# A change to a kernel

A Trainium2 kernel in Tile. Each change is traced through the code before it is run; then its result is given, and at the end why.

## The inputs

From the reference program:

~~~python
D_MODEL = 2048
BATCH = 1
SEQ = 256
DEPTH = 2
DEC_BATCH = 8
DEC_SEQ = 1
PAST_LEN = 1024
PAGE_SIZE = 128
MIX_WIDTH = D_MODEL
N_MEM = 256
MEM_HEADS = 4
MEM_HD = 128
MEM_Q_DIM = MEM_HEADS * MEM_HD
WINDOW = 128
SWA_HD = 64
SWA_Q_HEADS = (MIX_WIDTH - MEM_Q_DIM) // SWA_HD
SWA_KV_HEADS = 4
SWA_GROUP = SWA_Q_HEADS // SWA_KV_HEADS
SWA_Q_DIM = SWA_Q_HEADS * SWA_HD
SWA_KV_DIM = SWA_KV_HEADS * SWA_HD
N_BUCKETS = 32
MAX_DISTANCE = WINDOW
HG_DK = 128
HG_DV = 128
HG_HEADS = (MIX_WIDTH - MEM_Q_DIM) // HG_DV
HG_K_DIM = HG_HEADS * HG_DK
HG_V_DIM = HG_HEADS * HG_DV
HG_CHUNK = 64
N_SWA_LAYERS = (DEPTH + 1) // 2
N_HG_LAYERS = DEPTH // 2
SWA_SPLITS = (SWA_Q_DIM, SWA_KV_DIM, SWA_KV_DIM, MEM_Q_DIM, MIX_WIDTH)
HG_SPLITS = (HG_K_DIM, HG_K_DIM, HG_V_DIM, MEM_Q_DIM, MIX_WIDTH)
DEEPNORM_ALPHA = (2.0 * DEPTH) ** 0.25
DEEPNORM_BETA = (8.0 * DEPTH) ** -0.25
LN_EPS = 1e-5
RMS_EPS = 1e-6
kernel_name = 'swa_sink_hgrn2_memxattn_hybrid_step'
def setup_inputs(seed: int = 0) -> dict:
    key = jax.random.key(seed)
    ks = jax.random.split(key, 20)
    def nrm(k, shape, scale=1.0):
        return jax.random.normal(k, shape, jnp.float32) * scale
    win_buf = min(WINDOW, PAST_LEN)
    d_in = D_MODEL ** -0.5
    return {
        'x_prompt': nrm(ks[0], (BATCH, SEQ, D_MODEL)),
        'x_sample': nrm(ks[1], (DEC_BATCH, DEC_SEQ, D_MODEL)),
        'cache_mem_k': nrm(ks[2], (DEPTH, DEC_BATCH, N_MEM, MEM_HEADS, MEM_HD)),
        'cache_mem_v': nrm(ks[3], (DEPTH, DEC_BATCH, N_MEM, MEM_HEADS, MEM_HD)),
        'cache_swa_k': nrm(ks[4], (N_SWA_LAYERS, DEC_BATCH, win_buf, SWA_KV_HEADS, SWA_HD)),
        'cache_swa_v': nrm(ks[5], (N_SWA_LAYERS, DEC_BATCH, win_buf, SWA_KV_HEADS, SWA_HD)),
        'state_hgrn': nrm(ks[6], (N_HG_LAYERS, DEC_BATCH, HG_HEADS, HG_DK, HG_DV), 0.5),
        'mem_prompt': nrm(ks[7], (BATCH, N_MEM, D_MODEL)),
        'rel_bias': nrm(ks[8], (N_BUCKETS, SWA_Q_HEADS), 0.5),
        'swa_w_in': nrm(ks[9], (N_SWA_LAYERS, D_MODEL, sum(SWA_SPLITS)), d_in),
        'swa_sinks': nrm(ks[10], (N_SWA_LAYERS, SWA_Q_HEADS), 0.5),
        'hg_w_in': nrm(ks[11], (N_HG_LAYERS, D_MODEL, sum(HG_SPLITS)), d_in),
        'hg_lb_logits': nrm(ks[12], (DEPTH, HG_K_DIM)),
        'hg_norm_w': 1.0 + nrm(ks[13], (N_HG_LAYERS, HG_V_DIM), 0.02),
        'w_mem_k': nrm(ks[14], (DEPTH, D_MODEL, MEM_Q_DIM), d_in),
        'w_mem_v': nrm(ks[15], (DEPTH, D_MODEL, MEM_Q_DIM), d_in),
        'w_out': nrm(ks[16], (DEPTH, MIX_WIDTH, D_MODEL), DEEPNORM_BETA * MIX_WIDTH ** -0.5),
        'ln_w': 1.0 + nrm(ks[17], (DEPTH, D_MODEL), 0.02),
        'ln_b': nrm(ks[18], (DEPTH, D_MODEL), 0.02),
    }
def setup_inputs(seed=0):
    import zlib
    import numpy as np
    out = dict(_drawn_inputs(seed))
    spreads = {}
    factors = {'cache_mem_k': 4.951,
     'cache_mem_v': 3.771,
     'rel_bias': 3.549,
     'swa_sinks': 8.0,
     'hg_norm_w': 8.0}
    for name, (base, spread) in spreads.items():
        noise = np.random.default_rng([zlib.crc32(name.encode()), seed]).standard_normal(out[name].shape)
        drawn = base * np.exp(spread * noise) if base else spread * noise
        out[name] = jnp.asarray(drawn.astype(out[name].dtype))
    for name, factor in factors.items():
        out[name] = (out[name] * factor).astype(out[name].dtype)
    return out
~~~

## The kernel

This version passes the check below. Parts that the changes do not touch are left out, as marked.

~~~python
import math
from collections import deque
from contextlib import ExitStack
import numpy as np
import concourse.bass as bass
import concourse.tile as tile
from concourse import mybir
from concourse._compat import with_exitstack
F32 = mybir.dt.float32
F16 = mybir.dt.float16
I32 = mybir.dt.int32
AF = mybir.ActivationFunctionType
ALU = mybir.AluOpType
AX = mybir.AxisListType
P = 128
NC = 16
TP = 256
TS = 8
T = TP + TS
NQ = 12
LROW = P * 287 + 32
NM = 4
HD = 12
SW = 1024.0
SA = 8.0
SP = 1024.0
CP = 1.0 / (SW * SA)
CSWA = 0.125 / (SA * SA)
CMEM = (128.0 ** -0.5) / (SA * SA)
MASKED = -1.0e30
ALPHA = 4.0 ** 0.25
LN_EPS = 1e-5
RMS_EPS = 1e-6
LEVELS = (1, 2, 4, 8, 16, 32, 64)
NMASK = len(LEVELS) * 64
SM_LB = 0
SM_NORM = SM_LB + 2 * HD
SM_LNW = SM_NORM + HD
SM_LNB = SM_LNW + 2 * NC
SM_SINK = SM_LNB + 2 * NC
SM_N = SM_SINK + 26
class Stream:
    def __init__(self, nc, pool, nraw, nsplit):
        self.nc, self.pool = nc, pool
        self.nraw, self.nsplit = nraw, nsplit
        self.units = []
        self.raw = {}
        self.hl = {}
    def add(self, src, fn, scale=SW, pre=None, split=True):
        self.units.append((src, fn, scale, pre, split))
    def parts(self, i):
        n = 4 if i == 0 else 1
        w = 2048 // n
        return [slice(k * w, (k + 1) * w) for k in range(n)]
    def load(self, i):
        t = self.pool.tile([P, 2048], F32, tag="raw", name=f"raw{i}", bufs=self.nraw)
        for k, s in enumerate(self.parts(i)):
            self.nc.sync.dma_start(t[:, s], self.units[i][0][:, s])
            if i == 0:
                self.after_load(k)
        self.raw[i] = t
    def prep(self, i):
        _, _, scale, pre, split = self.units[i]
        raw = self.raw[i]
        if pre is not None:
            pre(raw)
        if not split:
            self.hl[i] = raw
            return
        hl = self.pool.tile([P, 2, 2048], F16, tag="hl", name=f"hl{i}", bufs=self.nsplit)
        for k, s in enumerate(self.parts(i)):
            if i == 0:
                self.before_split(k)
            self.nc.scalar.activation(hl[:, 0, s], raw[:, s], AF.Copy, scale=scale)
            self.nc.vector.scalar_tensor_tensor(
                hl[:, 1, s], raw[:, s], scale, hl[:, 0, s], op0=ALU.mult, op1=ALU.subtract
            )
        self.hl[i] = hl
    def run(self, pump):
        n = len(self.units)
        loaded = prepped = 0
        free = 0
        def loads():
            nonlocal loaded
            while loaded < n and loaded < free + self.nraw:
                self.load(loaded)
                loaded += 1
        loads()
        for i in range(n):
            while prepped < n and prepped < i + self.nsplit:
                self.prep(prepped)
                if self.units[prepped][4] and free == prepped:
                    free += 1
                prepped += 1
                loads()
            self.units[i][1](self.hl.pop(i))
            del self.raw[i]
            while free < prepped and (free <= i or self.units[free][4]):
                free += 1
            loads()
            pump(i)
@with_exitstack
def trunk_kernel(
    ctx: ExitStack,
    tc: tile.TileContext,
    xT: bass.AP,
    memT: bass.AP,
    w_in0: bass.AP,
    w_in1: bass.AP,
    w_mk: bass.AP,
    w_mv: bass.AP,
    w_o: bass.AP,
    c_mk: bass.AP,
    c_mv: bass.AP,
    c_sk: bass.AP,
    c_sv: bass.AP,
    state: bass.AP,
    small: bass.AP,
# ... lines 119 to 122 left out
    sel_d: bass.AP,
    y_o: bass.AP,
    mk_o: bass.AP,
    mv_o: bass.AP,
# ... lines 127 to 131 left out
    ss_o: bass.AP,
    dbg=None,
):
    nc = tc.nc
    mm = nc.tensor.matmul
    cp = ctx.enter_context(tc.tile_pool(name="cp", bufs=1))
    ps = ctx.enter_context(tc.tile_pool(name="ps", bufs=1, space=bass.MemoryType.PSUM))
    dp = ctx.enter_context(tc.tile_pool(name="dp", bufs=1, space=bass.MemoryType.DRAM))
    def bank(tag, bufs, name):
        return ps.tile([P, 512], F32, tag=tag, name=name, bufs=bufs)
    stream = Stream(nc, cp, 3, 3)
    xres = cp.tile([P, NC, T], F32, name="xres")
    small_t = cp.tile([P, SM_N], F32, name="small_t")
    nc.gpsimd.dma_start(small_t, small)
    ident = cp.tile([P, P], F32, name="ident")
    nc.gpsimd.dma_start(ident, ident_d)
    ident16 = cp.tile([P, P], F16, name="ident16")
    l0 = ExitStack()
    pm = l0.enter_context(tc.tile_pool(name="pm", bufs=1))
    rel_t = pm.tile([33, 24], F32, name="rel_t")
    nc.gpsimd.memset(rel_t[32:33], MASKED)
    nc.gpsimd.dma_start(rel_t[0:32], relb)
    oneh_t = pm.tile([33, 383 + P], F32, name="oneh_t")
    nc.scalar.dma_start(oneh_t, onehot_d)
    sinks_t = small_t[: TS * NQ, SM_SINK + 24 :]
    ones_ln = cp.tile([P, P], F32, name="ones_ln")
    nc.vector.memset(ones_ln, 1.0 / 2048.0)
    ones_rms = cp.tile([P, P], F32, name="ones_rms")
    nc.vector.memset(ones_rms, 1.0 / 128.0)
    eps_rms = cp.tile([P, 1], F32, name="eps_rms")
    nc.vector.memset(eps_rms, RMS_EPS)
    nsink = cp.tile([P, 24], F32, name="nsink")
    nsinks = pm.tile([TS * NQ, 2], F32, name="nsinks")
    lb = cp.tile([P, HD], F32, name="lb")
    hl_lb = cp.tile([P, 3, HD], F32, name="hl_lb")
    lbw = cp.tile([P, 4, HD], F32, name="lbw")
    l_t = pm.tile([24, 383], F32, name="l_t")
    l_d = dp.tile([24, LROW], F32, name="l_d")[:, :]
    bias_s = pm.tile([P, 2, NQ], F32, name="bias_s")
    def small_work():
        nc.vector.tensor_copy(ident16, ident)
        nc.vector.tensor_scalar_mul(nsink, small_t[:, SM_SINK : SM_SINK + 24], -1.0)
        nc.vector.tensor_scalar_mul(nsinks, sinks_t, -1.0)
        lg = small_t[:, SM_LB : SM_LB + 2 * HD].rearrange("p (l h) -> p l h", l=2)
        nc.vector.tensor_tensor(lbw[:, 0], lg[:, 0], lg[:, 1], op=ALU.max)
        for l in range(2):
            nc.vector.tensor_tensor(lbw[:, 1 + l], lg[:, l], lbw[:, 0], op=ALU.subtract)
        nc.scalar.activation(lbw[:, 1:3], lbw[:, 1:3], AF.Exp)
        nc.vector.tensor_tensor(lbw[:, 3], lbw[:, 1], lbw[:, 2], op=ALU.add)
        nc.vector.reciprocal(lbw[:, 0], lbw[:, 3])
        nc.vector.tensor_tensor(lbw[:, 1], lbw[:, 1], lbw[:, 0], op=ALU.mult)
        nc.vector.tensor_tensor(lbw[:, 2], lbw[:, 2], lbw[:, 0], op=ALU.mult)
        nc.vector.tensor_tensor(lbw[:, 3], lbw[:, 1], lbw[:, 2], op=ALU.add)
        nc.vector.tensor_tensor(lb, lbw[:, 3], lbw[:, 1], op=ALU.subtract)
        nc.vector.tensor_scalar(hl_lb[:, 0], lb, -0.5, 0.5, op0=ALU.mult, op1=ALU.add)
        nc.vector.tensor_scalar(hl_lb[:, 1], lb, 0.5, -0.5, op0=ALU.mult, op1=ALU.add)
        nc.vector.tensor_tensor(hl_lb[:, 2], lb, hl_lb[:, 0], op=ALU.add)
        lps = bank("sc", 2, "lps")
        mm(lps[:24, :383], rel_t, oneh_t[:, :383], start=True, stop=True)
        nc.vector.tensor_copy(l_t, lps[:24, :383])
        bps = bank("sc", 2, "bps")
        mm(bps[:, :24], oneh_t[:32, 383:], rel_t[:32], start=True, stop=True)
        nc.vector.tensor_copy(bias_s, bps[:, :24].rearrange("p (j a) -> p a j", a=2))
    def split_from(dst_hi, dst_lo, src, scale):
        nc.scalar.activation(dst_hi, src, AF.Copy, scale=scale)
        nc.vector.scalar_tensor_tensor(dst_lo, src, scale, dst_hi, op0=ALU.mult, op1=ALU.subtract)
    xhl = cp.tile([P, 2, NC, T], F16, name="xhl")
    mhl = pm.tile([P, 2, NC, TP], F16, name="mhl")
    mix = cp.tile([P, NC, T], F32, name="mix")
    bhl = cp.tile([P, 2, NC, T], F16, name="bhl")
    mqhl = cp.tile([P, 2, NM, T], F16, name="mqhl")
    mkhl = cp.tile([P, 2, NM, TP], F16, name="mkhl")
    mvhl = cp.tile([P, 2, 2, 512], F16, name="mvhl")
    def load_x(k):
        nc.sync.dma_start(xres[:, 4 * k : 4 * k + 4], xT[:, 4 * k : 4 * k + 4])
    def split_x(k):
        c = slice(4 * k, 4 * k + 4)
        split_from(xhl[:, 0, c], xhl[:, 1, c], xres[:, c], SA)
    stream.after_load, stream.before_split = load_x, split_x
    side = deque()
    def pump(n):
        for _ in range(n):
            while side:
                try:
                    next(side[0])
                    break
                except StopIteration:
                    side.popleft()
            if not side:
                return
    def drain():
        while side:
            for _ in side.popleft():
                pass
    def passes(out, lhs, rhs, start, stop):
        mm(out, lhs(0), rhs(0), start=start, stop=False)
        mm(out, lhs(0), rhs(1), start=False, stop=False)
        mm(out, lhs(1), rhs(0), start=False, stop=stop)
    def proj(hl, src, n, name):
        w = hl.rearrange("p s (c f) -> p s c f", c=NC)
        pt = bank("pj", 2, name)
        for c in range(NC):
            passes(pt[:, :n], lambda s: w[:, s, c], lambda s: src[:, s, c], c == 0, c == NC - 1)
        return pt[:, :n]
    p0 = l0.enter_context(tc.tile_pool(name="p0", bufs=1))
    qhl = p0.tile([P, 2, NQ, T], F16, name="qhl")
    kf = p0.tile([P, 2, T], F32, name="kf")
    khl = p0.tile([P, 2, 2, T], F16, name="khl")
    vf = p0.tile([P, 2, T], F32, name="vf")
    vhl = p0.tile([P, 2, 2, 256], F16, name="vhl")
    vsn = p0.tile([TS, 256], F32, name="vsn")
    tbias = {}
    def spread_bias(g):
        dst = bass.AP(tensor=l_d.tensor, offset=l_d.offset + g * 32 * 287, ap=[[LROW, 24], [288, 32], [1, 287]])
        src = l_t[:, 96 - 32 * g : 383 - 32 * g].unsqueeze(1).to_broadcast([24, 32, 287])
        nc.gpsimd.dma_start(dst, src)
    def load_bias(j):
        if j < NQ and j not in tbias:
            t = p0.tile([P, 2, 256], F32, tag="tb", name=f"tb{j}", bufs=2)
            src = bass.AP(tensor=l_d.tensor, offset=l_d.offset + 2 * j * LROW + 31, ap=[[287, P], [LROW, 2], [1, 256]])
            nc.sync.dma_start(t, src)
            tbias[j] = t
    def k_unit(p):
        def fn(hl):
            pt = proj(hl, xhl, T, f"k{p}")
            nc.scalar.activation(kf[:, p], pt, AF.Copy, scale=CP)
            split_from(khl[:, 0, p], khl[:, 1, p], pt, 1.0 / SW)
            if p == 1:
                nc.gpsimd.dma_start(kp_o, kf[:, :, P:TP])
        return fn
    def v_unit(p):
        def fn(hl):
            pt = proj(hl, xhl, T, f"v{p}")
            nc.scalar.activation(vf[:, p], pt, AF.Copy, scale=CP)
            if p == 1:
                nc.gpsimd.dma_start(vp_o, vf[:, :, P:TP])
            v_rows(p)
        return fn
    def v_rows(p):
        f = slice(p * P, (p + 1) * P)
        pt = bank("pt", 2, f"vt{p}")
        for n in range(2):
            nc.tensor.transpose(pt[:, n * P : (n + 1) * P], vf[:, p, n * P : (n + 1) * P], ident)
        nc.tensor.transpose(pt[:TS, 256:384], vf[:, p, TP:T], ident)
        src = pt[:, :256].rearrange("p (n f) -> p n f", n=2)
        split_from(vhl[:, 0, :, f], vhl[:, 1, :, f], src, SA)
        nc.vector.tensor_copy(vsn[:, f], pt[:TS, 256:384])
    def q_unit(j):
        def fn(hl):
            load_bias(j)
            load_bias(j + 1)
            pt = proj(hl, xhl, T, f"q{j}")
            split_from(qhl[:, 0, j], qhl[:, 1, j], pt, 1.0 / SW)
            side.append(swa_side(j))
        return fn
    def swa_side(j):
        pr = j // 6
        tb = tbias.pop(j)
        s = p0.tile([P, 2, 384], F32, tag="s", name=f"s{j}", bufs=2)
        nm = p0.tile([P, 2, 2], F32, tag="nm", name=f"nm{j}", bufs=2)
        z = p0.tile([P, 2, 2], F32, tag="z", name=f"z{j}", bufs=2)
        es = p0.tile([P, 2, 2], F32, tag="es", name=f"es{j}", bufs=2)
        seg = ((slice(0, P), slice(P, 256)), (slice(P, 384), slice(0, 256)))
        sc = [bank("sc", 2, f"sc{j}_{a}") for a in range(2)]
        for n in range(2):
            for a in range(2):
                r = slice(64 * a, 64 * a + 64)
                keys = slice(0, P) if n == 0 else slice(0, 256)
                passes(
                    sc[a][:, seg[n][0]],
                    lambda h: qhl[r, h, j, n * P : (n + 1) * P],
                    lambda h: khl[r, h, pr, keys],
                    True,
                    True,
                )
        for a in range(2):
# ... lines 308 to 337 left out
        for a in range(2):
            phl[a] = p0.tile([P, 2, 384], F16, tag="phl", name=f"phl{j}_{a}", bufs=2)
# ... lines 340 to 358 left out
    pss = {}
    def sk_pre(raw):
        v = raw.rearrange("p (r b k) -> p r b k", r=2, b=TS)
        nc.vector.tensor_copy(v[:, :, :, 0], kf[:, :, TP:T])
        nc.gpsimd.dma_start(ks_o, raw)
    def sk_unit(hl):
# ... lines 365 to 378 left out
        st = p0.tile([P, 2, TS, NQ], F32, name="st_s")
# ... lines 380 to 386 left out
        R = TS * NQ
# ... lines 388 to 390 left out
        rows = p0.tile([R, 2, P], F32, name="rows_sb")
        nm = p0.tile([R, 2], F32, name="nm_s")
        z = p0.tile([R, 2], F32, name="z_s")
        es = p0.tile([R, 2], F32, name="es_s")
# ... lines 395 to 408 left out
        phl = p0.tile([P, 2, 2, R], F16, name="phl_s")
        src = pb[:, : 2 * R].rearrange("p (a r) -> p a r", a=2)
        split_from(phl[:, 0], phl[:, 1], src, SP)
        pss["p"] = phl
    def sv_pre(raw):
        v = raw.rearrange("p (b f) -> p b f", b=TS)
        for b in range(TS):
            nc.gpsimd.dma_start(v[0:1, b], vsn[b : b + 1])
        nc.gpsimd.dma_start(vs_o, raw)
    def sv_unit(hl):
        v = hl.rearrange("p s (b f) -> p s b f", b=TS)
        phl = pss["p"]
# ... lines 421 to 437 left out
    def mq_unit(h):
        def fn(hl):
            pt = proj(hl, xhl, T, f"mq{h}")
            split_from(mqhl[:, 0, h], mqhl[:, 1, h], pt, 1.0 / SW)
        return fn
    def mk_unit(l, h):
        def fn(hl):
            pt = proj(hl, mhl, TP, f"mk{l}{h}")
            f = cp.tile([P, TP], F32, tag="ms", name=f"mkf{l}{h}", bufs=2)
            nc.scalar.activation(f, pt, AF.Copy, scale=CP)
            nc.gpsimd.dma_start(mk_o[l, :, h], f)
            split_from(mkhl[:, 0, h], mkhl[:, 1, h], pt, 1.0 / SW)
        return fn
    mvp = {}
    def mv_unit(l, t):
        def fn(hl):
            w = hl.rearrange("p s (c f) -> p s c f", c=4)
            if t == 0:
                mvp[l] = [bank("pj", 2, f"mv{l}{m}") for m in range(2)]
            for m in range(2):
                for c in range(4):
                    cc = 4 * t + c
                    ms = slice(m * P, (m + 1) * P)
                    out = mvp[l][m]
                    mm(out, mhl[:, 0, cc, ms], w[:, 0, c], start=cc == 0, stop=False)
                    mm(out, mhl[:, 0, cc, ms], w[:, 1, c], start=False, stop=False)
                    mm(out, mhl[:, 1, cc, ms], w[:, 0, c], start=False, stop=cc == NC - 1)
            if t == 3:
                for m in range(2):
                    f = cp.tile([P, 512], F32, tag="ms", name=f"mvf{l}{m}", bufs=2)
                    nc.scalar.activation(f, mvp[l][m], AF.Copy, scale=CP)
                    nc.gpsimd.dma_start(mv_o[l, :, m], f)
                    split_from(mvhl[:, 0, m], mvhl[:, 1, m], mvp[l][m], 1.0 / SW)
        return fn
    def memp_side(l, h):
        sc = bank("sc", 2, f"msc{l}{h}")
        s = cp.tile([P, 2, TP], F32, tag="ms", name=f"ms{l}{h}", bufs=2)
        nm = cp.tile([P, 2], F32, tag="mnm", name=f"mnm{l}{h}", bufs=2)
        z = cp.tile([P, 2], F32, tag="mz", name=f"mz{l}{h}", bufs=2)
# ... lines 477 to 487 left out
        pt = bank("pt", 2, f"mpt{l}{h}")
# ... lines 489 to 491 left out
        phl = cp.tile([P, 2, 512], F16, tag="mphl", name=f"mphl{l}{h}", bufs=2)
# ... lines 493 to 506 left out
    def ck_unit(l, t):
        def fn(hl):
            v = hl.rearrange("p s (b h m) -> p s b h m", b=2, h=NM)
            if t == 0:
                mst["s"] = bank("ms", 1, f"mss{l}")
            sv = mst["s"][:, :128].rearrange("p (m r s) -> p m r s", m=2, s=2)
            for bb in range(2):
                b = 2 * t + bb
                for h in range(NM):
                    for m in range(2):
                        r = b * NM + h
                        ms = slice(m * P, (m + 1) * P)
                        mm(sv[:, m, r], v[:, 0, bb, h, ms], mqhl[:, :, h, TP + b], start=True, stop=False)
                        mm(sv[:, m, r, 0:1], v[:, 1, bb, h, ms], mqhl[:, 0, h, TP + b : TP + b + 1], start=False, stop=True)
            if t == 3:
                mems_soft(l)
        return fn
    def mems_soft(l):
        R = TS * NM
        sv = mst["s"][:, :128].rearrange("p (r s) -> p r s", s=2)
        st = cp.tile([P, 2 * R], F32, tag="mst", name=f"mst{l}")
# ... lines 528 to 531 left out
        rows = cp.tile([R, TP], F32, tag="mrows", name=f"mrows{l}")
        nm = cp.tile([R, 1], F32, tag="mrnm", name=f"mrnm{l}")
        z = cp.tile([R, 1], F32, tag="mrz", name=f"mrz{l}")
        nc.vector.tensor_reduce(nm, pr[:R, :TP], axis=AX.X, op=ALU.max, negate=True)
        nc.vector.tensor_scalar_mul(nm, nm, CMEM)
        nc.scalar.activation(rows, pr[:R, :TP], AF.Exp, bias=nm, scale=CMEM, accum_out=z)
        nc.vector.reciprocal(z, z)
        nc.vector.tensor_scalar_mul(rows, rows, z)
# ... lines 540 to 542 left out
        phl = cp.tile([P, 2 * R, 2], F16, tag="msphl", name=f"msphl{l}")
        split_from(phl[:, :, 0], phl[:, :, 1], pb[:, : 2 * R], SP)
        mst["p"] = phl
    def cv_unit(l, t):
        def fn(hl):
            v = hl.rearrange("p s (b m f) -> p s b m f", b=2, m=2)
            R = TS * NM
            phl = mst["p"].rearrange("p (m r) s -> p m r s", m=2)
            if t == 0:
                mst["o"] = bank("ms", 1, f"mso{l}")
            ov = mst["o"][:, :64].rearrange("p (h b s) -> p h b s", h=NM, s=2)
            for bb in range(2):
                b = 2 * t + bb
                for h in range(NM):
                    r = b * NM + h
                    f = slice(h * P, (h + 1) * P)
                    for m in range(2):
                        mm(ov[:, h, b], v[:, 0, bb, m, f], phl[:, m, r], start=m == 0, stop=False)
                        mm(ov[:, h, b, 0:1], v[:, 1, bb, m, f], phl[:, m, r, 0:1], start=False, stop=m == 1)
            if t == 3:
                so = cp.tile([P, NM, TS], F32, tag="mso", name=f"msos{l}")
                nc.vector.tensor_reduce(so, ov, axis=AX.X, op=ALU.add)
                nc.scalar.activation(mix[:, NQ:, TP:T], so, AF.Copy, scale=1.0 / (SA * SP))
                done[l].add("mem")
        return fn
    def gate_unit(l, j):
        def fn(hl):
            pt = proj(hl, xhl, T, f"g{l}{j}")
            a = cp.tile([P, T], F32, tag="sil", name=f"sil{l}{j}", bufs=3)
            silu2(a, pt)
            fin[l].append((a, j))
            if len(fin[l]) >= 3:
                gate_fin(l)
        return fn
    fin = {0: deque(), 1: deque()}
    done = {0: set(), 1: set()}
    def gate_fin(l):
        a, j = fin[l].popleft()
        while j not in done[l]:
            pump(1)
        assert (("swa" if l == 0 else j) if j < NQ else "mem") in done[l]
        nc.vector.scalar_tensor_tensor(a, a, 0.5 * CP * SA, mix[:, j], op0=ALU.mult, op1=ALU.mult)
        nc.scalar.activation(bhl[:, 0, j], a, AF.Copy)
        nc.vector.tensor_tensor(bhl[:, 1, j], a, bhl[:, 0, j], op=ALU.subtract)
    def silu2(out, pt):
        nc.scalar.activation(out, pt, AF.Tanh, scale=0.5 * CP)
        nc.vector.scalar_tensor_tensor(out, out, 1.0, pt, op0=ALU.add, op1=ALU.mult)
    acc = {}
    def out_unit(l, i):
        def fn(hl):
            if i == 0:
                drain()
                while fin[l]:
                    gate_fin(l)
                for s in range(2):
                    acc[s] = cp.tile([P, T], F32, tag=f"acc{s}", name=f"acc{l}{s}")
            pt = proj(hl, bhl, T, f"o{l}{i}")
            z = xres[:, i]
            nc.vector.scalar_tensor_tensor(z, z, ALPHA / CP, pt, op0=ALU.mult, op1=ALU.add)
            if i == 0:
                first = nc.scalar.activation(acc[1], z, AF.Square)
                nc.scalar.activation(acc[0], z, AF.Copy)
                with tc.issue_after(first.ins):
                    nc.scalar.preload_act_table_set("natural_log_exp_and_others")
            elif i == NC - 1:
                acc[2] = cp.tile([P, T], F32, tag="sq", name=f"sq{l}{i}", bufs=2)
                nc.scalar.activation(acc[2], z, AF.Square)
            else:
                sq = cp.tile([P, T], F32, tag="sq", name=f"sq{l}{i}", bufs=2)
                nc.scalar.activation(sq, z, AF.Square)
                nc.vector.tensor_tensor(acc[0], acc[0], z, op=ALU.add)
                nc.vector.tensor_tensor(acc[1], acc[1], sq, op=ALU.add)
            if i == NC - 1:
                side.append(layer_norm(l))
                if l == 1:
                    drain()
        return fn
    def layer_norm(l):
        pm = bank("sc", 2, f"lnm{l}")
        pq = bank("sc", 2, f"lnq{l}")
        for i, t in enumerate((acc[0], xres[:, NC - 1])):
            mm(pm[:, :T], ones_ln, t, start=i == 0, stop=i == 1)
        for i, t in enumerate((acc[1], acc[2])):
            mm(pq[:, :T], ones_ln, t, start=i == 0, stop=i == 1)
        mean = cp.tile([P, T], F32, tag="mean", name=f"mean{l}")
        rstd = cp.tile([P, T], F32, tag="rstd", name=f"rstd{l}")
        nc.scalar.activation(rstd, pm[:, :T], AF.Square)
        nc.vector.tensor_copy(mean, pm[:, :T])
        eps = LN_EPS / (CP * CP)
        nc.vector.scalar_tensor_tensor(rstd, pq[:, :T], eps, rstd, op0=ALU.add, op1=ALU.subtract)
        r0 = cp.tile([P, T], F32, tag="sq", name=f"r0{l}", bufs=2)
        nc.scalar.activation(r0, rstd, AF.Ln)
        nc.scalar.activation(r0, r0, AF.Exp, scale=-0.5)
        nc.vector.tensor_tensor(rstd, rstd, r0, op=ALU.mult)
        nc.vector.scalar_tensor_tensor(rstd, rstd, -0.5, r0, op0=ALU.mult, op1=ALU.mult)
        nc.vector.scalar_tensor_tensor(rstd, rstd, 1.5, r0, op0=ALU.add, op1=ALU.mult)
        for i in range(NC):
            z = xres[:, i]
            k = l * NC + i
            w, b = (small_t[:, o + k : o + k + 1] for o in (SM_LNW, SM_LNB))
            eng = nc.gpsimd if l == 1 and i >= 9 else nc.vector
            eng.tensor_tensor(z, z, mean, op=ALU.subtract)
            nc.vector.scalar_tensor_tensor(z, z, w, rstd, op0=ALU.mult, op1=ALU.mult)
            nc.scalar.activation(z, z, AF.Identity, bias=b)
            if l == 0:
                split_from(xhl[:, 0, i], xhl[:, 1, i], z, SA)
                if i % 2 == 1:
                    yield
            elif i % 4 == 3 or i >= 13:
                f = i - 3 if i < 12 else (12 if i == 13 else i)
                eng = nc.scalar if i % 2 else nc.sync
                eng.dma_start(y_o[:, f : i + 1], xres[:, f : i + 1])
        if l == 0 and dbg is not None:
            nc.sync.dma_start(dbg, xres)
        yield
    def mem_unit(q):
        def fn(raw):
            v = raw.rearrange("p (c m) -> p c m", c=8)
            split_from(mhl[:, 0, 8 * q : 8 * q + 8], mhl[:, 1, 8 * q : 8 * q + 8], v, SA)
        return fn
    NB0 = {"k": 12, "v": 14, "q": 0, "mq": 16, "g": 20}
    NB1 = {"q": 0, "f": 12, "v": 24, "mq": 36, "g": 40}
    def wb(w, i):
        return w[i].rearrange("p c f -> p (c f)")
    for p in range(2):
        stream.add(wb(w_in0, NB0["k"] + p), k_unit(p))
    for p in range(2):
        stream.add(wb(w_in0, NB0["v"] + p), v_unit(p))
    for q in range(2):
        stream.add(memT[:, 8 * q : 8 * q + 8].rearrange("p c m -> p (c m)"), mem_unit(q), split=False)
    for j in range(NQ):
        stream.add(wb(w_in0, NB0["q"] + j), q_unit(j))
    for h in range(NM):
        stream.add(wb(w_in0, NB0["mq"] + h), mq_unit(h))
    for h in range(NM):
        stream.add(wb(w_mk[0], h), mk_unit(0, h))
    for t in range(4):
        stream.add(wb(w_mv[0], t), mv_unit(0, t))
    def with_side(fn, gens):
        def f(hl):
            fn(hl)
            side.extend(g() for g in gens)
        return f
    n_mem0 = len(stream.units)
    stream.units[n_mem0 - 1] = (
        stream.units[n_mem0 - 1][0],
        with_side(stream.units[n_mem0 - 1][1], [lambda h=h: memp_side(0, h) for h in range(NM)]),
        *stream.units[n_mem0 - 1][2:],
    )
    gates = {0: [lambda j=j: stream.add(wb(w_in0, NB0["g"] + j), gate_unit(0, j)) for j in range(NC)]}
    stream.add(c_sk, sk_unit, SA, sk_pre)
    gates[0][0]()
    gates[0][1]()
    stream.add(c_sv, sv_unit, SA, sv_pre)
    for t in range(4):
        stream.add(c_mk[0, t], ck_unit(0, t), SA)
        gates[0][2 + t]()
    gates[0][6]()
    for t in range(4):
        stream.add(c_mv[0, t], cv_unit(0, t), SA)
        gates[0][7 + t]()
    for j in range(11, NC):
        gates[0][j]()
    for i in range(NC):
        stream.add(wb(w_o[0], i), out_unit(0, i))
    for h in range(NM):
# ... lines 709 to 712 left out
    H = {}
    def open_l1():
        l0.close()
        p1 = l1.enter_context(tc.tile_pool(name="p1", bufs=1))
        H["p"] = p1
        H["mask"] = p1.tile([P, NMASK + P], I32, name="mask_t")
        nc.gpsimd.dma_start(H["mask"], mask_d)
        H["sel"] = p1.tile([2 * TS, TS, P], F16, name="sel_t")
        nc.gpsimd.dma_start(H["sel"], sel_d)
        H["st"] = [p1.tile([P, 4, P], F32, name=f"stt{i}") for i in range(2)]
        for t in H["st"]:
            nc.gpsimd.memset(t, 0.0)
    def f_unit(h):
        def fn(hl):
# ... lines 727 to 732 left out
            if i == 0:
                cur["fg"] = p1.tile([P, 2, T], F32, tag="fg", name=f"fg{h}", bufs=2)
                cur["kk"] = p1.tile([P, 2, T], F32, tag="kk", name=f"kk{h}", bufs=2)
                cur["ks8"] = p1.tile([P, 2, TS], F32, tag="ks8", name=f"ks8{h}", bufs=2)
            fg, kk, ks8 = cur["fg"][:, i], cur["kk"][:, i], cur["ks8"][:, i]
            th = p1.tile([P, T], F32, tag="th", name=f"th{h}", bufs=2)
            nc.scalar.activation(th, pt, AF.Tanh, scale=0.5 * CP)
            half, nhalf, mid = (hl_lb[:, k, h : h + 1] for k in range(3))
            nc.vector.tensor_scalar(fg, th, half, mid, op0=ALU.mult, op1=ALU.add)
            nc.vector.tensor_scalar(kk, th, nhalf, half, op0=ALU.mult, op1=ALU.add)
            nc.vector.tensor_scalar_mul(ks8, kk[:, TP:T], 1.0 / SA)
        return fn
    cur = {}
    def hq_unit(h):
        def fn(hl):
            p1 = H["p"]
            pt = proj(hl, xhl, T, f"hq{h}")
            if h % 2 == 0:
                cur["q"] = p1.tile([P, 2, T], F32, tag="hq", name=f"hqs{h}", bufs=2)
            silu2(cur["q"][:, h % 2], pt)
            if h % 2 == 1:
                side.append(hg_side(h // 2, cur["q"], cur["vn"], cur["fg"], cur["kk"]))
        return fn
    def hv_unit(h):
        def fn(hl):
            p1 = H["p"]
            i = h % 2
            pt = proj(hl, xhl, T, f"hv{h}")
            if i == 0:
                cur["vn"] = p1.tile([P, 2, 2, P], F32, tag="vn", name=f"vn{h}", bufs=2)
                cur["vr"] = p1.tile([2 * TS, 2, P], F16, tag="vr", name=f"vr{h}", bufs=2)
            vt = p1.tile([P, T], F32, tag="vt", name=f"hvt{h}", bufs=2)
            vs = p1.tile([P, 2 * TS], F16, tag="vs", name=f"vs{h}", bufs=2)
            nc.scalar.activation(vt, pt, AF.Copy, scale=CP)
            split_from(vs[:, :TS], vs[:, TS:], pt[:, TP:T], 1.0 / SW)
            hv_rows(h, vt, vs, cur["vn"], cur["vr"])
        return fn
    def hv_rows(h, vt, vs, vn, vr):
        i = h % 2
        pt = bank("pt", 2, f"hvp{h}")
        for c in range(2):
            nc.tensor.transpose(pt[:, c * P : (c + 1) * P], vt[:, c * P : (c + 1) * P], ident)
        nc.scalar.activation(vn[:, i].rearrange("p c v -> p (c v)"), pt[:, :256], AF.Copy)
        p16 = ps.tile([2 * TS, P], F16, tag="pt", name=f"hvr{h}", bufs=2)
        nc.tensor.transpose(p16, vs, ident16)
        nc.vector.tensor_copy(vr[:, i], p16)
    osb = {}
    def hg_side(pi, q, vn, fg, kk):
        p1, mask = H["p"], H["mask"]
        h0 = 2 * pi
        K = kk[:, :, :TP]
        Q = q[:, :, :TP]
# ... lines 785 to 792 left out
        qa = p1.tile([P, 2, TP], F32, tag="qa", name=f"qa{pi}", bufs=2)
        nc.vector.tensor_tensor(qa, Q, fg[:, :, :TP], op=ALU.mult)
        prod = p1.tile([P, 2 * TP], F32, tag="prod", name=f"prod{pi}", bufs=2)
# ... lines 796 to 830 left out
        kn = p1.tile([P, 4, P], F32, tag="kn", name=f"kn{pi}", bufs=1)
        nc.scalar.activation(kn.rearrange("p a k -> p (a k)"), pk, AF.Copy)
        yield
        pu = bank("pt", 2, f"pu{pi}")
        for hc in range(4):
            mm(pu[:, hc * P : (hc + 1) * P], kn[:, hc], vn[:, hc // 2, hc % 2], start=True, stop=True)
        puv = pu.rearrange("p (i c v) -> p i c v", i=2, c=2)
        s1 = p1.tile([P, 2, P], F32, tag="s1", name=f"s1{pi}", bufs=2)
        s2 = p1.tile([P, 2, P], F32, tag="s2", name=f"s2{pi}", bufs=2)
        nc.scalar.activation(s1, puv[:, :, 0], AF.Copy)
        for i in range(2):
            nc.vector.scalar_tensor_tensor(s2[:, i], s1[:, i], eg[:, i : i + 1], puv[:, i, 1], op0=ALU.mult, op1=ALU.add)
        nc.gpsimd.dma_start(sp_o[:, h0 : h0 + 2], s2)
        po = bank("pv", 1, f"hpo{pi}")
        for i in range(2):
            mm(po[:, i * TP : i * TP + P], vn[:, i, 0], st[:, 2 * i], start=True, stop=True)
            mm(po[:, i * TP + P : (i + 1) * TP], vn[:, i, 1], st[:, 2 * i + 1], start=True, stop=False)
            mm(po[:, i * TP + P : (i + 1) * TP], s1[:, i], qe[:, i], start=False, stop=True)
        o = osb[pi]
        nc.scalar.activation(o[:, :, :TP], po.rearrange("p (i t) -> p i t", i=2), AF.Copy, scale=0.5 * CP)
        yield
        sqs = []
        for i in range(2):
            sq = p1.tile([P, T], F32, tag="osq", name=f"osq{pi}{i}", bufs=2)
            nc.scalar.activation(sq, o[:, i], AF.Square)
            pm = bank("sc", 2, f"rms{pi}{i}")
            mm(pm[:, :T], ones_rms, sq, start=True, stop=True)
            nc.scalar.activation(sq, pm[:, :T], AF.Ln, bias=eps_rms)
            sqs.append(sq)
        for i in range(2):
            sq = sqs[i]
            nc.scalar.activation(sq, sq, AF.Exp, scale=-0.5)
            h = h0 + i
            nc.vector.scalar_tensor_tensor(
# ... lines 865 to 868 left out
    def state_unit(pi):
        def fn(raw):
            p1 = H["p"]
            R = raw.rearrange("p (i b v) -> p i b v", i=2, b=TS)
            q, vr, fgs, ks8 = cur["q"], cur["vr"], cur["fg"][:, :, TP:T], cur["ks8"]
            osb[pi] = p1.tile([P, 2, T], F32, tag="osb", name=f"osb{pi}", bufs=2)
            po = bank("ms", 1, f"hos{pi}")
            for i in range(2):
                h = 2 * pi + i
                for g in range(2):
                    pvb = bank("pt", 2, f"vb{h}{g}")
                    for bb in range(4):
                        mm(pvb[:, bb * P : (bb + 1) * P], H["sel"][:, 4 * g + bb], vr[:, i], start=True, stop=True)
                    for bb in range(4):
                        b = 4 * g + bb
                        s = R[:, i, b]
                        nc.scalar.activation(s, s, AF.Copy, scale=fgs[:, i, b : b + 1])
                        nc.vector.scalar_tensor_tensor(
                            s, pvb[:, bb * P : (bb + 1) * P], ks8[:, i, b : b + 1], s, op0=ALU.mult, op1=ALU.add
                        )
                        mm(po[:, i * TS + b : i * TS + b + 1], s, q[:, i, TP + b : TP + b + 1], start=True, stop=True)
            nc.gpsimd.dma_start(ss_o[pi], raw)
            nc.vector.tensor_scalar_mul(osb[pi][:, :, TP:T], po[:, : 2 * TS].rearrange("p (i b) -> p i b", i=2), 0.5 * CP)
        return fn
    for pi in range(HD // 2):
        for part, unit in (("f", f_unit), ("v", hv_unit), ("q", hq_unit)):
            for i in range(2):
                stream.add(wb(w_in1, NB1[part] + 2 * pi + i), unit(2 * pi + i))
        stream.add(state[pi], state_unit(pi), split=False)
    for h in range(NM):
        stream.add(wb(w_in1, NB1["mq"] + h), mq_unit(h))
    def mem1_sides(fn):
        return with_side(fn, [lambda h=h: memp_side(1, h) for h in range(NM)])
    u = stream.units[-1]
    stream.units[-1] = (u[0], mem1_sides(u[1]), *u[2:])
    def g1(j):
        stream.add(wb(w_in1, NB1["g"] + j), gate_unit(1, j))
    for t in range(4):
        stream.add(c_mk[1, t], ck_unit(1, t), SA)
        g1(t)
    for t in range(4):
        stream.add(c_mv[1, t], cv_unit(1, t), SA)
        g1(4 + t)
    for j in range(8, NC):
        g1(j)
    for i in range(NC):
        stream.add(wb(w_o[1], i), out_unit(1, i))
    def after(i):
        if i == 1:
            small_work()
        if 1 <= i < 5:
            spread_bias(i - 1)
        pump(1)
    stream.run(after)
    l1.close()
def _swa_heads():
    out = []
    for j in range(NQ):
        for a in range(2):
            out.append((2 * (j // 6) + a) * 6 + j % 6)
    return out
def _bucket(d):
    n = np.maximum(d, 0)
    nf = np.maximum(n, 1).astype(np.float32)
    big = 16 + (np.log(nf / np.float32(16)) / np.float32(math.log(8.0)) * np.float32(16)).astype(np.int32)
    return np.where(n < 16, n, np.minimum(big, 31))
def _constants():
# ... lines 936 to 946 left out
    for i, h in enumerate(LEVELS):
        col = np.arange(64)
        t = (col // h) * 2 * h + h + col % h
        m[:, i * 64 : (i + 1) * 64] = (s[:, None] // (2 * h) == t[None] // (2 * h)) & (s[:, None] % (2 * h) < h)
    m[:, NMASK:] = np.eye(P, dtype=np.int32)
    c["mask"] = m
# ... lines 953 to 958 left out
def _blocks(w):
    k, n = w.shape
    return np.ascontiguousarray(w.reshape(k // P, P, n // P, P).transpose(2, 1, 0, 3))
def layout(x):
# ... lines 963 to 967 left out
    tok = np.concatenate([x["x_prompt"][0], x["x_sample"][:, 0]], 0)
    a["xT"] = tok.T.reshape(NC, P, T).transpose(1, 0, 2)
    a["memT"] = x["mem_prompt"][0].T.reshape(NC, P, TP).transpose(1, 0, 2)
    w = x["swa_w_in"][0]
    a["w_in0"] = _blocks(np.concatenate([w[:, hcols], w[:, 1536:2560], w[:, 2560:][:, perm]], 1))
# ... lines 973 to 980 left out
    sk = x["cache_swa_k"][0].reshape(8, 128, 2, 2, 64)
    a["c_sk"] = sk.transpose(3, 4, 2, 0, 1).reshape(P, 2048)
    a["c_sv"] = x["cache_swa_v"][0].reshape(8, 128, 256).transpose(1, 0, 2).reshape(P, 2048)
    st = x["state_hgrn"][0].reshape(8, 6, 2, 128, 128)
    a["state"] = st.transpose(1, 3, 2, 0, 4).reshape(6, P, 2048)
    lbl = x["hg_lb_logits"].reshape(2, HD, P).transpose(2, 0, 1).reshape(P, 2 * HD)
    nw = x["hg_norm_w"][0].reshape(HD, P).T
    lnw = x["ln_w"].reshape(2, NC, P).transpose(2, 0, 1).reshape(P, 2 * NC)
    lnb = x["ln_b"].reshape(2, NC, P).transpose(2, 0, 1).reshape(P, 2 * NC)
    sinks = x["swa_sinks"][0][heads]
    rows = np.resize(sinks.reshape(NQ, 2), (P, 2))
# ... lines 992 to 995 left out
OUTS = {
    "y": (P, NC, T),
    "mk": (2, P, NM, TP),
    "mv": (2, P, 2, 512),
# ... lines 1000 to 1006 left out
def unlayout(r):
    y = r["y"].transpose(2, 1, 0).reshape(T, 2048)
    mk = r["mk"].transpose(0, 3, 2, 1)[:, None]
    mv = r["mv"].transpose(0, 2, 1, 3).reshape(2, 1, 256, 4, 128)
    order = np.concatenate([np.arange(1, P), [0]])
    def tk(a):
        return a.transpose(2, 1, 0).reshape(1, 1, P, 4, 64)
# ... lines 1014 to 1019 left out
INS = [
# ... lines 1021 to 1023 left out
def kernel(**inputs):
# ... lines 1025 to 1030 left out
    for name in INS:
        a = data[name]
        arrays[f"in_{name}"] = a
        args.append(nc.dram_tensor(f"in_{name}", a.shape, mybir.dt.from_np(a.dtype), kind="ExternalInput").ap())
    for name, shape in OUTS.items():
        args.append(nc.dram_tensor(f"out_{name}", shape, F32, kind="ExternalOutput").ap())
# ... lines 1037 to 1041 left out
~~~

## The check

Each version is built for the chip and then run in the instruction-level simulator with its race detector on. The run must end, and the outputs must be finite and agree with the reference within bounds. A version can fail by a data race, a semaphore race, a deadlock, NaN or inf, wrong values, a read of memory that it has not written, or a refusal by the build. The simulator fills memory that was never written with NaN and refuses most reads of bytes that still belong to an earlier tile. Tile gives a tile its slot at its first write; tiles of one tag take their slots in the order in which the code first writes them, while other ready work may be reordered; a deadlock over slots is found when the kernel is built.

## Change 1, to the kernel above

~~~diff
--- before.py
+++ after.py
@@ -18,6 +18,7 @@
 TS = 8
 T = TP + TS
 NQ = 12
+WARM = 10
 LROW = P * 287 + 32
 NM = 4
 HD = 12
@@ -49,7 +50,7 @@
     def add(self, src, fn, scale=SW, pre=None, split=True):
         self.units.append((src, fn, scale, pre, split))
     def parts(self, i):
-        n = 4 if i == 0 else 1
+        n = 4 if i < 3 else 1
         w = 2048 // n
         return [slice(k * w, (k + 1) * w) for k in range(n)]
     def load(self, i):
@@ -60,10 +61,8 @@
                 self.after_load(k)
         self.raw[i] = t
     def prep(self, i):
-        _, _, scale, pre, split = self.units[i]
+        _, _, scale, _, split = self.units[i]
         raw = self.raw[i]
-        if pre is not None:
-            pre(raw)
         if not split:
             self.hl[i] = raw
             return
@@ -72,9 +71,11 @@
             if i == 0:
                 self.before_split(k)
             self.nc.scalar.activation(hl[:, 0, s], raw[:, s], AF.Copy, scale=scale)
-            self.nc.vector.scalar_tensor_tensor(
+            lo = self.nc.vector.scalar_tensor_tensor(
                 hl[:, 1, s], raw[:, s], scale, hl[:, 0, s], op0=ALU.mult, op1=ALU.subtract
             )
+            if i == 0:
+                self.first_dve = lo
         self.hl[i] = hl
     def run(self, pump):
         n = len(self.units)
@@ -99,6 +100,8 @@
                 free += 1
             loads()
             pump(i)
+            if prepped < n and self.units[prepped][3] is not None:
+                self.units[prepped][3](self.raw[prepped])
 @with_exitstack
 def trunk_kernel(
     ctx: ExitStack,
@@ -139,7 +142,7 @@
     dp = ctx.enter_context(tc.tile_pool(name="dp", bufs=1, space=bass.MemoryType.DRAM))
     def bank(tag, bufs, name):
         return ps.tile([P, 512], F32, tag=tag, name=name, bufs=bufs)
-    stream = Stream(nc, cp, 3, 3)
+    stream = Stream(nc, cp, 4, 3)
     xres = cp.tile([P, NC, T], F32, name="xres")
     small_t = cp.tile([P, SM_N], F32, name="small_t")
     nc.gpsimd.dma_start(small_t, small)
@@ -151,7 +154,7 @@
     rel_t = pm.tile([33, 24], F32, name="rel_t")
     nc.gpsimd.memset(rel_t[32:33], MASKED)
     nc.gpsimd.dma_start(rel_t[0:32], relb)
-    oneh_t = pm.tile([33, 383 + P], F32, name="oneh_t")
+    oneh_t = cp.tile([33, 383 + P], F32, tag="ms", name="oneh_t", bufs=2)
     nc.scalar.dma_start(oneh_t, onehot_d)
     sinks_t = small_t[: TS * NQ, SM_SINK + 24 :]
     ones_ln = cp.tile([P, P], F32, name="ones_ln")
@@ -165,10 +168,13 @@
     lb = cp.tile([P, HD], F32, name="lb")
     hl_lb = cp.tile([P, 3, HD], F32, name="hl_lb")
     lbw = cp.tile([P, 4, HD], F32, name="lbw")
-    l_t = pm.tile([24, 383], F32, name="l_t")
+    l_t = cp.tile([24, 383], F32, tag="ms", name="l_t", bufs=2)
     l_d = dp.tile([24, LROW], F32, name="l_d")[:, :]
     bias_s = pm.tile([P, 2, NQ], F32, name="bias_s")
     def small_work():
+        with tc.issue_after(stream.first_dve.ins), tc.issue_after(first_mm[0].ins):
+            small_ops()
+    def small_ops():
         nc.vector.tensor_copy(ident16, ident)
         nc.vector.tensor_scalar_mul(nsink, small_t[:, SM_SINK : SM_SINK + 24], -1.0)
         nc.vector.tensor_scalar_mul(nsinks, sinks_t, -1.0)
@@ -208,6 +214,10 @@
         c = slice(4 * k, 4 * k + 4)
         split_from(xhl[:, 0, c], xhl[:, 1, c], xres[:, c], SA)
     stream.after_load, stream.before_split = load_x, split_x
+    warm = cp.tile([P, 512], F16, tag="ms", name="warm", bufs=2)
+    nc.vector.memset(warm, 0.0)
+    for i in range(WARM):
+        mm(bank("pv", 1, f"warm{i}"), warm[:, :P], warm, start=True, stop=True)
     side = deque()
     def pump(n):
         for _ in range(n):
@@ -223,15 +233,17 @@
         while side:
             for _ in side.popleft():
                 pass
+    first_mm = []
     def passes(out, lhs, rhs, start, stop):
         mm(out, lhs(0), rhs(0), start=start, stop=False)
         mm(out, lhs(0), rhs(1), start=False, stop=False)
-        mm(out, lhs(1), rhs(0), start=False, stop=stop)
+        return mm(out, lhs(1), rhs(0), start=False, stop=stop)
     def proj(hl, src, n, name):
         w = hl.rearrange("p s (c f) -> p s c f", c=NC)
         pt = bank("pj", 2, name)
         for c in range(NC):
-            passes(pt[:, :n], lambda s: w[:, s, c], lambda s: src[:, s, c], c == 0, c == NC - 1)
+            last = passes(pt[:, :n], lambda s: w[:, s, c], lambda s: src[:, s, c], c == 0, c == NC - 1)
+        first_mm.append(last)
         return pt[:, :n]
     p0 = l0.enter_context(tc.tile_pool(name="p0", bufs=1))
     qhl = p0.tile([P, 2, NQ, T], F16, name="qhl")
@@ -595,7 +607,7 @@
                 while fin[l]:
                     gate_fin(l)
                 for s in range(2):
-                    acc[s] = cp.tile([P, T], F32, tag=f"acc{s}", name=f"acc{l}{s}")
+                    acc[s] = cp.tile([P, T], F32, tag="mphl", name=f"acc{l}{s}", bufs=2)
             pt = proj(hl, bhl, T, f"o{l}{i}")
             z = xres[:, i]
             nc.vector.scalar_tensor_tensor(z, z, ALPHA / CP, pt, op0=ALU.mult, op1=ALU.add)
@@ -624,10 +636,10 @@
             mm(pm[:, :T], ones_ln, t, start=i == 0, stop=i == 1)
         for i, t in enumerate((acc[1], acc[2])):
             mm(pq[:, :T], ones_ln, t, start=i == 0, stop=i == 1)
-        mean = cp.tile([P, T], F32, tag="mean", name=f"mean{l}")
-        rstd = cp.tile([P, T], F32, tag="rstd", name=f"rstd{l}")
+        mean = cp.tile([P, T], F32, tag="sil", name=f"mean{l}", bufs=3)
+        rstd = cp.tile([P, T], F32, tag="sil", name=f"rstd{l}", bufs=3)
         nc.scalar.activation(rstd, pm[:, :T], AF.Square)
-        nc.vector.tensor_copy(mean, pm[:, :T])
+        nc.scalar.activation(mean, pm[:, :T], AF.Copy)
         eps = LN_EPS / (CP * CP)
         nc.vector.scalar_tensor_tensor(rstd, pq[:, :T], eps, rstd, op0=ALU.add, op1=ALU.subtract)
         r0 = cp.tile([P, T], F32, tag="sq", name=f"r0{l}", bufs=2)
@@ -648,10 +660,9 @@
                 split_from(xhl[:, 0, i], xhl[:, 1, i], z, SA)
                 if i % 2 == 1:
                     yield
-            elif i % 4 == 3 or i >= 13:
-                f = i - 3 if i < 12 else (12 if i == 13 else i)
-                eng = nc.scalar if i % 2 else nc.sync
-                eng.dma_start(y_o[:, f : i + 1], xres[:, f : i + 1])
+            elif i % 2 == 1 or i == NC - 2:
+                f = i - 1 if i < NC - 2 else i
+                nc.sync.dma_start(y_o[:, f : i + 1], xres[:, f : i + 1])
         if l == 0 and dbg is not None:
             nc.sync.dma_start(dbg, xres)
         yield
@@ -668,14 +679,19 @@
         stream.add(wb(w_in0, NB0["k"] + p), k_unit(p))
     for p in range(2):
         stream.add(wb(w_in0, NB0["v"] + p), v_unit(p))
-    for q in range(2):
-        stream.add(memT[:, 8 * q : 8 * q + 8].rearrange("p c m -> p (c m)"), mem_unit(q), split=False)
     for j in range(NQ):
         stream.add(wb(w_in0, NB0["q"] + j), q_unit(j))
+        if j in (6, 9):
+            q = (j - 6) // 3
+            stream.add(memT[:, 8 * q : 8 * q + 8].rearrange("p c m -> p (c m)"), mem_unit(q), split=False)
     for h in range(NM):
         stream.add(wb(w_in0, NB0["mq"] + h), mq_unit(h))
+        if h == 0:
+            stream.add(c_sk, sk_unit, SA, sk_pre)
     for h in range(NM):
         stream.add(wb(w_mk[0], h), mk_unit(0, h))
+        if h == 1:
+            stream.add(c_sv, sv_unit, SA, sv_pre)
     for t in range(4):
         stream.add(wb(w_mv[0], t), mv_unit(0, t))
     def with_side(fn, gens):
@@ -690,10 +706,8 @@
         *stream.units[n_mem0 - 1][2:],
     )
     gates = {0: [lambda j=j: stream.add(wb(w_in0, NB0["g"] + j), gate_unit(0, j)) for j in range(NC)]}
-    stream.add(c_sk, sk_unit, SA, sk_pre)
     gates[0][0]()
     gates[0][1]()
-    stream.add(c_sv, sv_unit, SA, sv_pre)
     for t in range(4):
         stream.add(c_mk[0, t], ck_unit(0, t), SA)
         gates[0][2 + t]()
@@ -914,10 +928,11 @@
     for i in range(NC):
         stream.add(wb(w_o[1], i), out_unit(1, i))
     def after(i):
-        if i == 1:
+        if i == 2:
             small_work()
-        if 1 <= i < 5:
-            spread_bias(i - 1)
+        if 2 <= i < 4:
+            spread_bias(2 * i - 4)
+            spread_bias(2 * i - 3)
         pump(1)
     stream.run(after)
     l1.close()
~~~

### Trace

**Step 1. The hunks, in order.**
- `WARM = 10`.
- `parts`: units 0 to 2 move in quarters of 512 columns.
- `prep` no longer calls `pre`; it records `first_dve` at i == 0. `run` calls `pre` on `self.raw[prepped]` after `pump(i)`.
- `raw` has 4 slots.
- `oneh_t` and `l_t` move from pool `pm` to `cp`, tag `ms` (2 slots).
- `small_work` wraps `small_ops` in two `issue_after` blocks.
- `warm` (tag `ms`), one memset, ten matmuls into PSUM tag `pv`.
- `passes` returns its last matmul; `proj` appends it to `first_mm`.
- `acc` tiles take tag `mphl` (2), `mean` and `rstd` take `sil` (3); `mean` is written by ScalarE.
- `y_o` stores are regrouped.
- The mem units, `c_sk` and `c_sv` move in the unit list.
- `after`: `small_work` at i == 2, two `spread_bias` calls at each of 2 and 3.

**Step 2. Quarters.** For i = 1, s runs over 0:512 to 1536:2048. `load` writes every quarter of `raw` and `prep` reads the same four. `after_load` and `before_split` stay under `i == 0`, so x is loaded and split once, in chunks 0 to 3. Coverage is complete.

**Step 3. Is `pre` called once, before its split, on a loaded tile?** At i = 0 the inner loop makes prepped = 3; afterwards each trip adds one, so after trip i prepped is i + 3.
The new order is k 0-1, v 2-3, q0-q6 at 4-10, mem0 11, q7-q9 12-14, mem1 15, q10-q11 16-17, mq0 18, `c_sk` 19, mq1-3 20-22, mk0-1 23-24, `c_sv` 25, mk2-3 26-27, mv 28-31.
`sk_pre` runs after trip 16 and unit 19 is prepped in trip 17. `sv_pre` runs after trip 22 and unit 25 is prepped in trip 23. Each runs once.
Is `raw[19]` present? After unit 15 ran, `while free < prepped and ...` carries `free` to 18, so loading reaches 21. For 25, `free` is 25 and loading reaches 28. At the last trips `prepped < n` is false. The sources `kf` and `vsn` were written by units 0 to 3.

**Step 4. Slots of `raw` around unsplit units.** At i = 9 unit 11 is prepped with split false, so `free` stays 11 and loaded stops at 15. Trips 10 and 11 prep 12 and 13, both loaded. Unit 11 then runs, and `free` goes to 14. Tile 15 takes a slot that an earlier tile has released; the readers of tiles 11 to 13, `mem_unit` among them, are traced before its load. No cycle arises.

**Step 5. Tag `ms`: three early tiles, two slots.** First writes in code order are `oneh_t` (DMA), `warm` (memset), `l_t` (copy in `small_ops`). `l_t` needs one of the two to be released. `warm` is last read by the tenth warm matmul. If it had to be the slot of `oneh_t`, its last read is the `bps` matmul, traced after the `l_t` copy. Does `bps` need that copy? `mm(bps[:, :24], oneh_t[:32, 383:], rel_t[:32], ...)` reads only `oneh_t` and `rel_t`, and `sc` has two banks, so `bps` need not wait for `lps` to be read. Either assignment proceeds. `l_t` is last read by the spreads at i = 3, and `mkf` is first written at unit 23. Widths are 2044, 1532 and 1024 bytes in a 2048-byte slot.

**Step 6. Warm matmuls.** `warm[:, :P]` is [128,128], the moving operand [128,512] fp16, the output one 2 KiB bank. The memset writes all 512 columns first. Ten tiles pass through the single `pv` slot, all written by TensorE, each with start and stop set. The later `pv` groups belong to new tiles. The Trainium skill says a `first_mm` matmul clears the bits of the bank, which a later group's start does again.

**Step 7. `issue_after`.** VectorE instructions of `small_ops` follow the last quarter of unit 0's split; TensorE ones follow the last matmul of k0. Does either target need something from `small_ops`? k0 reads `xhl` and `hl` only. `first_mm` is filled by trip 0 and read at i = 2; its name is bound before `stream.run`. No cycle.

**Step 8. Bias table before its first read.** Spreads are 0, 1 at i = 2 (2·2−4, 2·2−3) and 2, 3 at i = 3. `q_unit(0)` is unit 4, so `load_bias(0)` is traced after all four. `nsink` is written at i = 2 and the first `swa_side` starts after trip 4. Both `tb` slots are used at the same relative pumps as q0 to q6 follow each other; later mem units add pumps only.

**Step 9. Moved units and what they read.** `mhl` is complete at unit 15 and first read at 23. All of `qhl` is written by 17, `sk_unit` is 19. `sv_unit` (25) reads `pss["p"]` from 19 and precedes the gates, whose assertion wants "swa". `n_mem0 - 1` is still mv3. `mv_unit` holds both `pj` banks over 28 to 31, and neither moved unit lies inside. The bodies of `sk_unit`, `sv_unit` and the side are partly left out; their bank use is undetermined. `gate_fin(0)` still starts after all sides are queued.

**Step 10. `acc` in `mphl`.** 1056 bytes fit a 2048-byte slot. `drain()` traces every `memp_side` before the first accumulator write, so both slots come free. They are last read by the first matmuls of `layer_norm`, ahead of any `memp_side(1)`; in layer 1 nothing follows.

**Step 11. `mean`, `rstd` in `sil`.** `out_unit` at i == 0 empties `fin[l]`, so the three slots are free of gate tiles. LN0 holds two over its yields; nothing takes `sil` until `gate_unit(1)`, long after. LN1 is drained at once. ScalarE may read PSUM, and `pm` is complete by then. `AF.Copy` keeps fp32, so values hold.

**Step 12. Output.** Odd i = 1 to 13 store pairs 0-1 to 12-13; i = 14 stores 14; i = 15 has f = 15. All 16 rows are stored once, after their `Identity`.

**Step 13. Space.** Layer 0: +8192 for `raw`, −2048 and −1536 for `oneh_t`, `l_t`, −4·1056 for `acc0`, `acc1`, `mean`, `rstd`: 384 bytes net. Printed tiles: `cp` about 155.5 KB, `pm` 16.6 KB, `p0` 38.2 KB, near 210,360 of about 212,800 bytes. For layer 1, `cp` grows by 3968; with the printed `p1` tiles the sum is near 206,840. Any tiles on the left-out lines of `swa_side` and `hg_side` would add to these totals. The printed lines fit, with a thin margin.

**Step 14. Weighing.** No fault was met. The riskiest new access is `l_t` taking a slot in `ms` beside `oneh_t` and `warm`; the `bps` line, which does not need `l_t`, closes it. The relocated `pre` is closed by prepped = i + 3. What remains is the space on unprinted lines. The forecast is that the version will pass.

Verdict before the run: it passes the check (chance of passing: 82 in 100).

### Result

The version passed the check.

## Why change 1 passed

A near version produced NaN or inf:

~~~text
NonfiniteError: l_d_89 has 16384 nan elements, 25%
~~~

From that version to this one (the hunks that bear on the fault; 14 others are left out):

~~~diff
--- before.py
+++ after.py
@@ -915,8 +929,9 @@
         stream.add(wb(w_o[1], i), out_unit(1, i))
     def after(i):
-        if i == 1:
+        if i == 2:
             small_work()
-        if 1 <= i < 5:
-            spread_bias(i - 1)
+        if 2 <= i < 4:
+            spread_bias(2 * i - 4)
+            spread_bias(2 * i - 3)
         pump(1)
     stream.run(after)
~~~

The place most easily broken is the relative-bias table `l_d`. `load_bias` reads two of its rows through a hand-built pattern whose partitions reach into the ranges of all four `spread_bias(g)` writes. Tile orders a read only behind writes already traced, so every spread must precede the first `load_bias` in the code.

With the mem units moved behind `q6` and `q9`, `q_unit(0)` is unit 4 (k 0-1, v 2-3). The near version's unit list is not printed, but the share of NaN in the message fits only if it already has `q_unit(0)` at unit 4. It keeps `if 1 <= i < 5: spread_bias(i - 1)`. Its `spread_bias(3)` comes after unit 4 has called `load_bias(0)` and `load_bias(1)`.

The message fits exactly. Partition p reads elements 287p+31 to 287p+286 of a row. Spreads 0 to 2 end at element 27582, and p = 96 starts at 27583. Partitions 96-127 are unwritten: 32·2·256 = 16384 of 65536, 25%.

This version runs `spread_bias(2 * i - 4)` and `spread_bias(2 * i - 3)` at i = 2 and 3, so all four are traced before unit 4. In the earlier kernel the two mem units stood before the q units: `q_unit(0)` was unit 6, and the last spread came after unit 4. The rule comes from the code's trace order and the message. On a chip (not run) the near version would likely load stale DRAM bytes.

The trace in hindsight. Step 8 decided it: spreads 0, 1 at i = 2 and 2, 3 at i = 3, all before `q_unit(0)` at unit 4. It did not work out how little room there is: one trip later for the last pair would fail. Recounted: prepped = i + 3 and units 19 and 25 in step 3, the slot walk in step 4, the widths 2044, 1532 and 1024 in step 5, and the 384 and 3968 bytes in step 13. Steps 9 and 13 rested partly on left-out bodies (`sk_unit`, `sv_unit`, `swa_side`, `hg_side`); the pass settles for the build and simulator that the space fits and that no slot cycle arises there.

To carry over. When units of a stream are reordered, recount the trip at which each one runs against work pinned to fixed trip numbers, such as `spread_bias` in `after`, and check that every write of a DRAM table is traced before its first read.
